# Hybrid attention and retention block followed by a feed-forward layer

A Trainium2 kernel in raw Bass, and a series of changes to it. Each change is traced through the code, then its result is given.

The kernel normalises the input, runs eight attention and eight retention heads, adds their projection to the stream `xs`, and then runs a feed-forward layer as 16 pairs of Strassen-style block products. The sync engine loads weight slabs into five `raw` slots; `raw_plan` chooses each slot and the `slab_lo` count (for the first loads a `lo_done` count) at which its earlier tenant has been read. For each slab the scalar engine copies a high part into a three-slab ring (`hi_slab`, `slab_hi`), the vector engine subtracts to get the low part (`lo_slab`, `slab_lo`), and the tensor engine multiplies and counts `slab_used`. Each pair has 11 steps, `R1` to `P4`. The slabs "a", "b", "d" and "e" are also summed in place by `sum_slabs`, which counts `summed`, and `hi_slab` waits for those counts before it reads a summed slab.

## The inputs

The reference program's inputs, by name, type and shape:

~~~text
x: float32 [1, 256, 2048]
norm1_g: float32 [1, 2048]
w_in: float32 [1, 2048, 7168]
ret_norm_g: float32 [1, 1024]
q_norm_g: float32 [1, 128]
k_norm_g: float32 [1, 128]
rel_bias: float32 [1, 8, 192]
w_out: float32 [1, 2048, 2048]
norm2_g: float32 [1, 2048]
w_ff1: float32 [1, 2048, 8192]
w_ff2: float32 [1, 8192, 2048]
~~~

## The kernel

This version passes the check below. Parts that the changes do not touch are left out, as marked.

~~~python
from contextlib import ExitStack
import numpy as np
import concourse.bass as bass
from concourse import mybir
P = 128
D_MODEL, SEQ, CHUNK = 2048, 256, 64
HEADS, HD = 8, 128
D_FF = 4 * D_MODEL
REL_CLIP = 128
EPS, GN_EPS = 1e-6, 1e-5
ROPE_BASE = 10000.0
MT = SEQ // P
KT = D_MODEL // P
N_ATT, N_RET, N = 3 * HD, 4 * HD, 512
SLAB_KT = 4
SLABS = KT // SLAB_KT
PIECES = 8
PIECE_KT = KT // PIECES
SLOTS = 4
AHEAD = 2
OUT_GROUPS = D_MODEL // N
WARM_UP = 13
FF_ROUNDS = D_FF // D_MODEL
G_OUT = 2 * HEADS
SCORE_COLS = SEQ + P
G_LAST = G_OUT + OUT_GROUPS - 2
RING = 3
RAW = 5
FORMS = 11
A11, A12, A22, S1, S2N, S3N, S4, REST = 0, 1, 2, 3, 4, 5, 6, 7
PAIRS = 4 * FF_ROUNDS
STEPS = 11
R1, Q1, R2, P5, R3, P6, R4, Q2, P7, P3, P4 = range(STEPS)
MIX_ORDER = list(range(HEADS, 2 * HEADS)) + list(range(HEADS))
GV_NORM1, GV_NORM2, GV_RET, GV_Q, GV_K = 0, KT, 2 * KT, 2 * KT + HEADS, 2 * KT + HEADS + 1
GV = GV_K + 1
def hybrid_block(nc, x, x_cols, w_att, w_ret, w_out, w_up, w_down, gains, rel_windows, rope_cos, rope_sin, decay, out):
    f32, f32r = mybir.dt.float32, mybir.dt.float32r
    ALU, ACT, AX = mybir.AluOpType, mybir.ActivationFunctionType, mybir.AxisListType
    with ExitStack() as ctx:
        def sb(name, shape, dt=f32):
            return ctx.enter_context(nc.sbuf_tensor(name, shape, dt))
        def sem(name):
            return ctx.enter_context(nc.semaphore(name))
        base = (nc.sbuf_base + 31) // 32 * 32
        arena = sb("arena", [P, 204 * 256])
        def at(name, kb, shape, dt=f32):
            return nc.alloc_sbuf_tensor_at(name, shape, dt, offset=base + int(kb * 1024))
# ... lines 49 to 119 left out
        acc = [[ctx.enter_context(nc.psum_tensor(f"acc{p}{m}", [P, N], f32)) for m in range(MT)] for p in range(2)]
        bankA, bankB, bankC, bankD = [ctx.enter_context(nc.psum_tensor(f"bank{b}", [P, N], f32)) for b in "ABCD"]
# ... lines 122 to 174 left out
        r_qT_ok = sem("r_qT_ok")
        r_kT_ok = sem("r_kT_ok")
        r_scores = sem("r_scores")
        r_sT_ok = sem("r_sT_ok")
        r_y = sem("r_y")
        r_st_ok = sem("r_st_ok")
        r_mv_ok = sem("r_mv_ok")
        r_ve_ok = sem("r_ve_ok")
        r_rs_ok = sem("r_rs_ok")
        r_eg_ok = sem("r_eg_ok")
        r_eg1_ok = sem("r_eg1_ok")
        r_sg_ok = sem("r_sg_ok")
        r_gate_ok = sem("r_gate_ok")
        r_z_ok = sem("r_z_ok")
        r_zn_ok = sem("r_zn_ok")
        r_ZT = sem("r_ZT")
        r_mix_hi = sem("r_mix_hi")
        r_mix_lo = sem("r_mix_lo")
        slab_used = sem("slab_used")
        half_used = sem("half_used")
        slab_hi = sem("slab_hi")
        slab_lo = sem("slab_lo")
        raw_in = [sem(f"raw_in{r}") for r in range(RAW)]
        summed = sem("summed")
        q1_ok = sem("q1_ok")
        u1_ok = sem("u1_ok")
        u2_ok = sem("u2_ok")
        u3_ok = sem("u3_ok")
        v4_ok = sem("v4_ok")
        xs_ok = sem("xs_ok")
        up_ok = sem("up_ok")
        x_tr = sem("x_tr")
        x_stage = sem("x_stage")
        x_mix = sem("x_mix")
        hF_hi_ok = sem("hF_hi_ok")
        hF_lo_ok = sem("hF_lo_ok")
        relu_ok = sem("relu_ok")
        hid_ok = sem("hid_ok")
        hid_tr = sem("hid_tr")
        d_stage = sem("d_stage")
        d_mix = sem("d_mix")
        dF_hi_ok = sem("dF_hi_ok")
        dF_lo_ok = sem("dF_lo_ok")
        stored = sem("stored")
        def piece_cols(n):
            return PIECE_KT * n
        def piece(buffer, q, first, last):
            start = q % SLOTS * PIECE_KT * N
            return buffer[:, start + first:start + last]
        def tile_cols(m):
            return slice(m * P, (m + 1) * P)
        def kind(p):
            return "R" if p < 0 else "UUDD"[p % 4]
        def weights(p):
            if p < 0:
                return w_out, OUT_GROUPS - 2
            g, c = p // 4, 2 * (p % 2)
            return (w_up, 4 * g + c) if kind(p) == "U" else (w_down, 4 * g + c)
        def sources(p):
            order = []
            if p <= PAIRS:
                order += [(p - 1, "R1")]
                order += [(p, "a"), (p, "b")] if p < PAIRS else []
                order += [(p - 1, "R2")]
                order += [(p, "d")] if p < PAIRS else []
                order += [(p - 1, "R3"), (p - 1, "R4")]
                order += [(p, "e")] if p < PAIRS else []
            return order
        LAST_READ = {"R1": R1, "R2": R2, "R3": R3, "R4": R4, "a": P4, "b": P7, "d": P3, "e": P7}
        def raw_plan():
            free = {4: (-5, 0), 0: (-4, 2), 1: (-3, 4), 2: (-2, 6), 3: (-1, 8)}
            uses = {r: 0 for r in range(RAW)}
            plan = {}
            for p in range(PAIRS + 1):
                for owner, name in sources(p):
                    r = min(free, key=lambda r: free[r][0])
                    uses[r] += 1
                    plan[owner, name] = (r, 16 * uses[r], free[r])
                    free[r] = (STEPS * p + LAST_READ[name], None)
            return plan
        PLAN = raw_plan()
        SLAB_OF = {"a": (0, 0), "b": (1, 0), "e": (0, 1), "d": (1, 1), "R1": (0, 2), "R2": (0, 3), "R3": (1, 2), "R4": (1, 3)}
        SLAB_OF_OUT = {"R1": (1, 0), "R2": (1, 1), "R3": (1, 2), "R4": (1, 3)}
        READ_AT = {Q1: "a", P5: "a", P6: "a", P4: "a", P7: "b", P3: "d", Q2: "e", R1: "R1", R2: "R2", R3: "R3", R4: "R4"}
        SLABS_ALL = STEPS * PAIRS + 4
        def step_of(s):
            if s < STEPS * PAIRS:
                return s // STEPS, s % STEPS
            return PAIRS, (R1, R2, R3, R4)[s - STEPS * PAIRS]
        def slab_no(p, step):
            return STEPS * p + step if p < PAIRS else STEPS * PAIRS + (R1, R2, R3, R4).index(step)
        def raw_of(s):
            p, step = step_of(s)
            name = READ_AT[step]
            return PLAN[p - 1 if name[0] == "R" else p, name]
        def ring(s):
            return slice((s + 2) % RING * SLAB_KT * N, ((s + 2) % RING + 1) * SLAB_KT * N)
        def bank_read(engine, p, n):
            if kind(p) == "U":
                engine.wait_ge(up_ok, 8 * (p // 4) + 4 * (p % 4) + n + 1)
            elif kind(p) == "D":
                engine.wait_ge(acc_read_dve, added(p) + n + 1)
            else:
                engine.wait_ge(acc_read_dve, 2 * (OUT_GROUPS - 2) + n + 1)
        def added(p):
            return 2 * OUT_GROUPS + 4 * (2 * (p // 4) + p % 4 - 2)
        block = ctx.enter_context(nc.Block())
        @block.sync
        def _(sp):
            def load_slab(g, s, src, n):
                if not isinstance(g, int) or g > 0:
                    sp.wait_ge(lo_done, 8 * g - 8 + 2 * s + 2)
                sp.dma_start(raw[:, s, 0:SLAB_KT * n], src).then_inc(slab_in[s], 16)
            def load_group(g, table, index, n):
                for s in range(SLABS):
                    load_slab(g, s, table[bass.ds(index * (SLABS * P) + s * P, P), :], n)
            half_x, half_w = PIECE_KT * SEQ, PIECE_KT * N_ATT
            x_pieces = x_cols.rearrange("p k t -> p (k t)")
            for q in range(PIECES):
                s, o = q // 2, q % 2
                sp.dma_start(xc[s][:, o * half_x:(o + 1) * half_x],
                             x_pieces[:, q * half_x:(q + 1) * half_x]).then_inc(xc_in[q], 16)
                sp.dma_start(raw[:, s, o * half_w:(o + 1) * half_w],
                             w_att[s * P:(s + 1) * P, o * half_w:(o + 1) * half_w]).then_inc(
                                 slab_in[s] if o else half_in[s], 16)
                if q == 0:
                    sp.dma_start(gv[:], gains).then_inc(gains_in, 16)
            x_rows = x.rearrange("b (m p) d -> p (b m) d", p=P)
            for c in range(OUT_GROUPS):
                sp.dma_start(xs[:, :, c * N:(c + 1) * N], x_rows[:, :, c * N:(c + 1) * N]).then_inc(x_in[c], 16)
                if c == 0:
                    load_slab(1, 0, w_ret[0:P, :], N_RET)
            load_slab(1, 1, w_ret[P:2 * P, :], N_RET)
            load_slab(1, 2, w_ret[2 * P:3 * P, :], N_RET)
            sp.dma_start(bias[:], rel_windows).then_inc(bias_in, 16)
            load_slab(1, 3, w_ret[3 * P:4 * P, :], N_RET)
            sp.dma_start(cosb[:], rope_cos.rearrange("(m p) d -> p m d", p=P)).then_inc(rope_in, 16)
            sp.dma_start(sinb[:], rope_sin.rearrange("(m p) d -> p m d", p=P)).then_inc(rope_in, 16)
            sp.wait_ge(xc_lo, KT // 2)
            sp.dma_start(dec[:], decay).then_inc(decay_in, 16)
            with sp.Fori(1, HEADS) as h:
                load_group(2 * h, w_att, h, N_ATT)
                load_group(2 * h + 1, w_ret, h, N_RET)
            for c in range(OUT_GROUPS - 1):
                load_group(G_OUT + c, w_out, c, N)
            for p in range(PAIRS + 1):
                for owner, name in sources(p):
                    table, first = weights(owner)
                    c, k = SLAB_OF[name] if owner >= 0 else SLAB_OF_OUT[name]
                    r, _, (after, pieces) = PLAN[owner, name]
                    if pieces:
                        sp.wait_ge(lo_done, 8 * G_LAST + pieces)
                    elif after >= 0:
                        sp.wait_ge(slab_lo, after + 1)
                    row = ((first + c) * SLABS + k) * P
                    sp.dma_start(raw[:, r, :], table[row:row + P, :]).then_inc(raw_in[r], 16)
            out_rows = out.rearrange("b (m p) d -> p (b m) d", p=P)
            for c in range(4):
                for m in range(MT):
                    sp.wait_ge(acc_read_dve, added(PAIRS - 2 + c // 2) + 2 * (c % 2) + m + 1)
                    sp.dma_start(out_rows[:, m, c * N:(c + 1) * N], xs[:, m, c * N:(c + 1) * N]).then_inc(stored, 16)
            sp.wait_ge(stored, 4 * MT * 16)
        @block.gpsimd
        def _(pool):
            nc.gpsimd.memset(neg_half[:], -0.5).then_inc(half_ok, 1)
            nc.gpsimd.memset(ident[:], 0.0).then_inc(zeroed, 1)
            pool.wait_ge(zeroed, 1)
            nc.gpsimd.affine_select(out=ident[:], in_=ident[:], compare_op=ALU.not_equal, fill=1.0, base=0,
                                    pattern=[[-1, P]], channel_multiplier=1).then_inc(ident_ok, 1)
            pool.wait_ge(half_ok, 1)
            pool.wait_ge(me_ok, 1)
            nc.gpsimd.tensor_tensor(rstd1[:], me[:], neg_half[:, 0:MT], ALU.pow).then_inc(rstd1_ok, 1)
            pool.wait_ge(bias_in, 16)
            nc.gpsimd.memset(bias[0:CHUNK, :, P + CHUNK:2 * P], -1e30).then_inc(mask_ok, 1)
            def att_power(h):
                pool.wait_ge(a_ms_ok, h + 1)
                nc.gpsimd.tensor_tensor(a_rs[:], a_ms[:], neg_half[:], ALU.pow).then_inc(a_rs_ok, 1)
            def ret_power(h):
                pool.wait_ge(r_ve_ok, h + 1)
                nc.gpsimd.tensor_tensor(r_rs[:], r_ve[:], neg_half[:, 0:MT], ALU.pow).then_inc(r_rs_ok, 1)
            with pool.Fori(0, HEADS) as h:
                att_power(h)
                ret_power(h)
            pool.wait_ge(me2_ok, 1)
            nc.gpsimd.tensor_tensor(rstd2[:], me2[:], neg_half[:, 0:MT], ALU.pow).then_inc(rstd2_ok, 1)
        @block.tensor
        def _(pe):
            def group(g, par, hi, lo, order, n, acc_free, work):
                for j in range(PIECES):
                    pe.wait_ge(lo_done, 8 * g + j + 1)
                    for m in range(MT):
                        if j == 0:
                            acc_free(m)
                        for t in range(PIECE_KT):
                            k = order[PIECE_KT * j + t]
                            first, last = (j == 0 and t == 0), (j == PIECES - 1 and t == PIECE_KT - 1)
                            wh = piece(w_hi, j, t * n, (t + 1) * n)
                            wl = piece(w_lo, j, t * n, (t + 1) * n)
                            o = acc[par][m][:, 0:n]
                            nc.tensor.matmul(o, hi[:, k, tile_cols(m)], wh, start=first, stop=False)
                            nc.tensor.matmul(o, hi[:, k, tile_cols(m)], wl, start=False, stop=False)
                            mm = nc.tensor.matmul(o, lo[:, k, tile_cols(m)], wh, start=False, stop=last)
                        if j == PIECES - 1 and m == 0:
                            mm.then_inc(m0_done, 1)
                    mm.then_inc(piece_used, 1)
                    for f in work.get(j, ()):
                        f()
            def free_by_act(groups):
                return lambda m: pe.wait_ge(acc_read_act, 2 * groups + m + 1)
            def free_by_dve(groups):
                return lambda m: pe.wait_ge(acc_read_dve, 2 * groups + m + 1)
            def unused(m):
                pass
# ... lines 388 to 405 left out
            def att_pv(h):
                pe.wait_ge(a_pT_ok, h + 1)
                nc.tensor.matmul(bankC[:, 0:SEQ], ap_[:, 0, 2 * HD:3 * HD], a_pT[:, 0:SEQ], start=True, stop=False)
                nc.tensor.matmul(bankC[:, P:SEQ], ap_[:, 1, 2 * HD:3 * HD], a_pT[:, SEQ:SEQ + P],
                                 start=False, stop=True).then_inc(a_pv, 1)
            def ret_T(h):
                pe.wait_ge(r_qk_ok, h + 1)
# ... lines 413 to 423 left out
            def ret_y(h):
# ... lines 425 to 427 left out
                nc.tensor.matmul(bankC[:, P:SEQ], r_sT[:, P:SEQ], v[0], start=True, stop=False)
                nc.tensor.matmul(bankC[:, P:SEQ], r_sT[:, SEQ:SEQ + P], v[1], start=False, stop=True).then_inc(r_y, 1)
            def ret_ZT(h):
                pe.wait_ge(r_zn_ok, h + 1)
# ... lines 432 to 434 left out
            def att_work(h):
                return {4: [lambda: att_T(h)], 5: [lambda: att_scores(h)], 7: [lambda: att_PT(h)]}
            def ret_work(h):
                return {0: [lambda: att_pv(h)], 3: [lambda: ret_T(h)], 4: [lambda: ret_scores(h)],
                        5: [lambda: ret_y(h)], 7: [lambda: ret_ZT(h)]}
# ... lines 440 to 465 left out
            for c in range(OUT_GROUPS - 1):
                free = [free_by_act(G_OUT - 2), free_by_act(G_OUT - 1), free_by_dve(0)][c]
                group(G_OUT + c, c % 2, zT_hi, zT_lo, MIX_ORDER, N, free,
                      work if c == 0 else {1: [lambda: x_blocks(c - 1)]})
            def product(p, step, hi, lo, form, bank, alone):
                s = slab_no(p, step)
                pe.wait_ge(slab_lo, s + 1)
                wh, wl = w_hi[:, ring(s)], w_lo[:, ring(s)]
                for t in range(SLAB_KT):
                    cols = slice(t * N, (t + 1) * N)
                    nc.tensor.matmul(bank[:], hi[:, form, tile_cols(t)], wh[:, cols], start=t == 0, stop=False)
                    nc.tensor.matmul(bank[:], hi[:, form, tile_cols(t)], wl[:, cols], start=False, stop=False)
                    mm = nc.tensor.matmul(bank[:], lo[:, form, tile_cols(t)], wh[:, cols], start=False,
                                          stop=alone and t == SLAB_KT - 1)
                mm.then_inc(slab_used, 1)
            def rest(p, step, hi, lo, form, banks, opens, closes):
                s = slab_no(p, step)
                pe.wait_ge(slab_lo, s + 1)
                wh, wl = w_hi[:, ring(s)], w_lo[:, ring(s)]
                for m in range(MT):
                    for t in range(SLAB_KT):
                        cols = slice(t * N, (t + 1) * N)
                        nc.tensor.matmul(banks[m][:], hi[:, form + m, tile_cols(t)], wh[:, cols],
                                         start=opens[m] and t == 0, stop=False)
                        nc.tensor.matmul(banks[m][:], hi[:, form + m, tile_cols(t)], wl[:, cols], start=False, stop=False)
                        mm = nc.tensor.matmul(banks[m][:], lo[:, form + m, tile_cols(t)], wh[:, cols], start=False,
                                              stop=closes and t == SLAB_KT - 1)
                    if closes and m == 0:
                        mm.then_inc(half_used, 1)
                mm.then_inc(slab_used, 1)
            def rest_out(step, j):
                s = slab_no(0, step)
                pe.wait_ge(slab_lo, s + 1)
                wh, wl = w_hi[:, ring(s)], w_lo[:, ring(s)]
                for m in range(MT):
                    if j == 0:
                        pe.wait_ge(acc_read_dve, 2 * (OUT_GROUPS - 3) + m + 1)
                    bank = (bZ, bW)[m]
                    for t in range(SLAB_KT):
                        k = MIX_ORDER[SLAB_KT * j + t]
                        cols = slice(t * N, (t + 1) * N)
                        nc.tensor.matmul(bank[:], zT_hi[:, k, tile_cols(m)], wh[:, cols], start=j == 0 and t == 0, stop=False)
                        nc.tensor.matmul(bank[:], zT_hi[:, k, tile_cols(m)], wl[:, cols], start=False, stop=False)
                        mm = nc.tensor.matmul(bank[:], zT_lo[:, k, tile_cols(m)], wh[:, cols], start=False,
                                              stop=j == SLABS - 1 and t == SLAB_KT - 1)
                    if j == SLABS - 1 and m == 0:
                        mm.then_inc(half_used, 1)
                mm.then_inc(slab_used, 1)
            def hid_blocks(u, second):
                g = u // 4
                for m in range(MT):
                    n = 4 * (u % 4) + 2 * second + m
                    pe.wait_ge(hid_ok, 8 * g + n + 1)
                    if n < 2 and g == 0:
                        pe.wait_ge(x_stage, 2 * OUT_GROUPS)
                    elif n < 2:
                        pe.wait_ge(dF_lo_ok, FORMS * g)
                    elif n < 6:
                        pe.wait_ge(d_stage, 4 * g + n - 1)
                    else:
# ... lines 526 to 529 left out
            for p in range(PAIRS + 1):
                prev, g = p - 1, p // 4
                up, live = kind(p) == "U", p < PAIRS
                hi, lo = (hF_hi, hF_lo) if up else (dF_hi, dF_lo)
                was_up = kind(prev) == "U"
                hi_, lo_ = (hF_hi, hF_lo) if was_up else (dF_hi, dF_lo)
                def forms(n):
                    if up:
                        pe.wait_ge(hF_lo_ok, n)
                    else:
                        pe.wait_ge(dF_lo_ok, FORMS * g + n)
                def rest_forms(n):
                    if was_up:
                        pe.wait_ge(hF_lo_ok, n)
                    else:
                        pe.wait_ge(dF_lo_ok, FORMS * (prev // 4) + n)
                if prev < 0:
                    rest_out(R1, 0)
                else:
                    rest_forms(9)
                    rest(p, R1, hi_, lo_, REST, (bH, bY), (False, False), False)
                if live:
                    forms(1)
                    if p > 0:
                        pe.wait_ge(u2_ok, p)
                    product(p, Q1, hi, lo, A11, bX, True)
                if prev < 0:
                    x_blocks(OUT_GROUPS - 2)
                    rest_out(R2, 1)
                else:
                    rest_forms(11)
                    rest(p, R2, hi_, lo_, REST + 2, (bH, bY), (False, False), True)
                if live:
                    forms(3)
                    if p > 0:
                        pe.wait_ge(v4_ok, p)
                    product(p, P5, hi, lo, S1, bF, True)
                if prev < 0:
                    rest_out(R3, 2)
                else:
                    bank_read(pe, prev - 1, 3)
                    rest(p, R3, hi_, lo_, REST, (bZ, bW), (False, True), False)
                if live:
                    forms(6)
                    pe.wait_ge(q1_ok, p + 1)
                    product(p, P6, hi, lo, S2N, bX, True)
                if was_up:
                    hid_blocks(prev, 0)
                if prev < 0:
                    rest_out(R4, 3)
                else:
                    rest(p, R4, hi_, lo_, REST + 2, (bZ, bW), (False, False), True)
                if live:
                    forms(7)
                    bank_read(pe, prev, 0)
                    product(p, Q2, hi, lo, A12, bH, False)
                    pe.wait_ge(u1_ok, p + 1)
                    product(p, P7, hi, lo, S3N, bX, True)
                    bank_read(pe, prev, 2)
                    product(p, P3, hi, lo, S4, bZ, False)
                    if was_up:
                        hid_blocks(prev, 1)
                    if prev < 0:
                        x_blocks(OUT_GROUPS - 1)
                    bank_read(pe, prev, 1)
                    product(p, P4, hi, lo, A22, bY, False)
        @block.scalar
        def _(act):
            def hi_piece(g, q, n):
                if isinstance(g, int) and g == 0:
                    act.wait_ge(slab_in[q // 2] if q % 2 else half_in[q // 2], 16)
                elif q % 2 == 0:
                    act.wait_ge(slab_in[q // 2], 16 * g + 16)
                if not isinstance(g, int) or 8 * g + q >= SLOTS:
                    act.wait_ge(piece_used, 8 * g + q + 1 - SLOTS)
                nc.scalar.activation(piece(w_hi, q, 0, PIECE_KT * n),
                                     raw[:, q // 2, (q % 2) * PIECE_KT * n:(q % 2 + 1) * PIECE_KT * n],
                                     ACT.Copy).then_inc(hi_done, 1)
            def group(g, n, n_next, work):
                for j in range(PIECES):
                    if j + AHEAD < PIECES:
                        hi_piece(g, j + AHEAD, n)
                    elif n_next:
                        hi_piece(g + 1, j + AHEAD - PIECES, n_next)
                    for f in work.get(j, ()):
                        f()
# ... lines 616 to 622 left out
            def att_proj(h):
                act.wait_ge(rstd1_ok, 1)
                for m in range(MT):
                    evacuate(2 * h, 0, m, ap_[:, m, :], ACT.Copy, rstd1[:, m:m + 1])
# ... lines 627 to 634 left out
            def att_qT(h):
                act.wait_ge(a_T, h + 1)
                nc.scalar.activation(a_qT[:], bankA[:, 0:SEQ], ACT.Copy, scale=gq[:, 0:1]).then_inc(a_qT_ok, 1)
# ... lines 638 to 642 left out
            def att_pT(h):
                act.wait_ge(a_PT, h + 1)
                nc.scalar.activation(a_pT[:], bankD[:, 0:SCORE_COLS], ACT.Copy).then_inc(a_pT_ok, 1)
            def att_mix(h):
                act.wait_ge(a_pv, h + 1)
                nc.scalar.activation(zT_hi[:, HEADS + h, :], bankC[:, 0:SEQ], ACT.Copy).then_inc(a_mix_hi, 1)
            def ret_proj(h):
                for m in range(MT):
                    evacuate(2 * h + 1, 1, m, rp[:, m, :], ACT.Copy, rstd1[:, m:m + 1])
            def ret_exp(h):
                act.wait_ge(acc_read_act, 4 * h + 4)
                nc.scalar.activation(r_eg[:], rp[:, :, 3 * HD:4 * HD], ACT.Exp, scale=-1.0).then_inc(r_eg_ok, 1)
            def ret_qT(h):
                act.wait_ge(r_T, h + 1)
                nc.scalar.activation(r_qT[:], bankA[:, 0:SEQ], ACT.Copy).then_inc(r_qT_ok, 1)
# ... lines 658 to 663 left out
            def ret_mix(h):
                act.wait_ge(r_ZT, h + 1)
                nc.scalar.activation(zT_hi[:, h, :], bankA[:, 0:SEQ], ACT.Copy,
                                     scale=gv[:, bass.ds(h + GV_RET, 1)]).then_inc(r_mix_hi, 1)
            def att_work(h):
                return {0: [lambda: att_proj(h)], 1: [lambda: att_squares(h)], 4: [lambda: att_qT(h)],
                        6: [lambda: att_exp(h)], 7: [lambda: att_pT(h)]}
            def ret_work(h):
                return {0: [lambda: ret_proj(h), lambda: att_mix(h)], 2: [lambda: ret_exp(h)],
                        3: [lambda: ret_qT(h)], 6: [lambda: ret_scale(h)], 7: [lambda: ret_mix(h)]}
# ... lines 674 to 686 left out
            def squares(m, c, sums, before, spare=junk[:]):
                if before:
                    act.wait_ge(squared, before)
                nc.scalar.activation(spare, xs[:, m, c * N:(c + 1) * N], ACT.Square, scale=D_MODEL ** -0.5,
                                     accum_out=sums[:, m, c:c + 1]).then_inc(squared, 1)
            def x_squares():
                for c in range(OUT_GROUPS):
                    act.wait_ge(x_in[c], 16)
                    squares(0, c, ss, c)
            work[PIECES - 1] = [x_squares]
            group(0, N_ATT, N_RET, work)
            act.wait_ge(gq_ok, 1)
            with act.Fori(0, HEADS - 1) as i:
                group(2 * i + 1, N_RET, N_ATT, att_work(i))
                group(2 * i + 2, N_ATT, N_RET, ret_work(i))
            group(G_OUT - 1, N_RET, N, att_work(HEADS - 1))
            work = ret_work(HEADS - 1)
            work = {0: work[0] + work[2], 1: work[3], 4: work[6], 5: work[7]}
            group(G_OUT, N, N, work)
            def hi_slab(s):
                if s >= SLABS_ALL:
                    return
                p, step = step_of(s)
                r, loaded, _ = raw_of(s)
                if step in (P5, P6, P7, P4):
                    act.wait_ge(summed, 4 * p + (P5, P6, P7, P4).index(step) + 1)
                else:
                    act.wait_ge(raw_in[r], loaded)
                if s == 1:
                    act.wait_ge(piece_used, 8 * G_LAST + 6)
                elif s == 2:
                    act.wait_ge(piece_used, 8 * G_LAST + 8)
                elif s >= RING:
                    act.wait_ge(slab_used, s - RING + 1)
                nc.scalar.activation(w_hi[:, ring(s)], raw[:, r, :], ACT.Copy).then_inc(slab_hi, 1)
            def x_hi_of(form, src):
                nc.scalar.activation(hF_hi[:, form, :], src, ACT.Copy).then_inc(hF_hi_ok, 1)
            def x_forms_first():
                act.wait_ge(x_stage, 1)
                x_hi_of(A11, sx[:, 0, :])
                act.wait_ge(x_mix, 1)
                x_hi_of(S3N, sx[:, 4, :])
            def x_forms_second():
                act.wait_ge(x_mix, 2)
                x_hi_of(S1, sx[:, 1, :])
                x_hi_of(A12, sx[:, 2, :])
                x_hi_of(A22, sx[:, 3, :])
                act.wait_ge(x_mix, 3)
                x_hi_of(S2N, sx[:, 0, :])
                act.wait_ge(x_mix, 4)
                x_hi_of(S4, sx[:, 2, :])
            def x_rest(c):
                for m in range(MT):
                    act.wait_ge(x_stage, 2 * c + m + 1)
                    x_hi_of(REST + 2 * (c - 2) + m, sx[:, 3 + m if c == 2 else m, :])
            def stream_squares(c):
                act.wait_ge(acc_read_dve, 2 * c + 2)
                for m in range(MT):
                    squares(m, c, ss2, OUT_GROUPS + MT * c + m, hid[:, 0, :])
# ... lines 746 to 748 left out
            def relu(u, m, second):
                n = 8 * (u // 4) + 4 * (u % 4) + 2 * second + m
                act.wait_ge(up_ok, n + 1)
                nc.scalar.activation(hid[:, m, :], hid[:, m, :], ACT.Relu, scale=rstd2[:, m:m + 1]).then_inc(relu_ok, 1)
# ... lines 753 to 756 left out
            def keep_q1(p):
                act.wait_ge(slab_used, slab_no(p, Q1) + 1)
                if p > 0:
                    bank_read(act, p - 1, 0)
                nc.scalar.activation(q1[:], bX[:], ACT.Copy).then_inc(q1_ok, 1)
            def stage(u, n):
                act.wait_ge(hid_tr, 8 * (u // 4) + n + 1)
                nc.scalar.activation(sd[:, n, :], bT[n % 2][:], ACT.Copy).then_inc(d_stage, 1)
            def d_hi(form, src):
                nc.scalar.activation(dF_hi[:, form, :], src, ACT.Copy).then_inc(dF_hi_ok, 1)
            def d_rest(u, n):
                act.wait_ge(hid_tr, 8 * (u // 4) + 4 + n + 1)
                d_hi(REST + n, bT[n % 2][:])
# ... lines 770 to 835 left out
        def _(dve):
# ... lines 837 to 842 left out
            def group(g, n, n_next, work):
                for j in range(PIECES):
                    if j + AHEAD < PIECES:
                        lo_piece(g, j + AHEAD, n)
                    elif n_next:
                        lo_piece(g + 1, j + AHEAD - PIECES, n_next)
                    for f in work.get(j, ()):
                        f()
            def att_mean_squares(h):
                dve.wait_ge(a_ss_ok, h + 1)
                nc.vector.tensor_scalar(a_ms[:], a_ss[:], EPS, None, ALU.add).then_inc(a_ms_ok, 1)
            def att_norm(h):
                dve.wait_ge(a_rs_ok, h + 1)
# ... lines 856 to 865 left out
            def att_bias_max(h):
# ... lines 867 to 869 left out
                nc.vector.tensor_tensor(a_s[:, 0:P], bankC[:, 0:P], hb[:, P:2 * P], ALU.add)
                nc.vector.tensor_tensor(a_s[:, P:P + SEQ], bankC[:, P:P + SEQ], hb, ALU.add).then_inc(a_s_ok, 1)
                dve.wait_ge(a_s_ok, h + 1)
                nc.vector.tensor_reduce(a_mx[:, 0:1], a_s[:, 0:P], AX.X, ALU.max)
# ... lines 874 to 901 left out
            def ret_rotated(h):
                dve.wait_ge(r_cs_ok, h + 1)
                nc.vector.tensor_tensor(r_qk[:], r_c[:], r_s[:], ALU.add).then_inc(r_qk_ok, 1)
            def ret_kT(h):
                dve.wait_ge(r_T, h + 1)
                nc.vector.tensor_copy(r_kT[:], bankB[:, 0:SEQ]).then_inc(r_kT_ok, 1)
            def ret_sigmoid(h):
                dve.wait_ge(r_eg_ok, h + 1)
                nc.vector.tensor_scalar(r_eg1[:], r_eg[:], 1.0, None, ALU.add).then_inc(r_eg1_ok, 1)
                dve.wait_ge(r_eg1_ok, h + 1)
                nc.vector.reciprocal(r_sg[:], r_eg1[:]).then_inc(r_sg_ok, 1)
# ... lines 913 to 918 left out
            def ret_norm(h):
# ... lines 920 to 929 left out
                dve.wait_ge(r_mv_ok, h + 1)
                nc.vector.tensor_scalar(r_ve[:], r_mv[:, :, 1], GN_EPS, None, ALU.add).then_inc(r_ve_ok, 1)
                dve.wait_ge(r_gate_ok, h + 1)
                for m in range(MT):
# ... lines 934 to 943 left out
            def att_work(h):
                return {2: [lambda: att_mean_squares(h)], 3: [lambda: att_norm(h)], 4: [lambda: att_kT(h)],
                        5: [lambda: att_bias_max(h)], 6: [lambda: att_probs(h)]}
# ... lines 947 to 963 left out
            def x_mean_squares():
                for c in range(OUT_GROUPS):
                    dve.wait_ge(x_in[c], 16)
                    cols = xs[:, 1, c * N:(c + 1) * N]
                    nc.vector.tensor_tensor_reduce(rp[:, c % MT, :], cols, cols, 1.0 / D_MODEL, 0.0,
                                                   ALU.mult, ALU.add, ss[:, 1, c:c + 1]).then_inc(squared_dve, 1)
                    if c:
                        dve.wait_ge(squared_dve, c)
                dve.wait_ge(squared_dve, OUT_GROUPS)
                dve.wait_ge(squared, OUT_GROUPS)
                nc.vector.tensor_reduce(ms[:], ss[:], AX.X, ALU.add).then_inc(ms_ok, 1)
                dve.wait_ge(ms_ok, 1)
                nc.vector.tensor_scalar(me[:], ms[:], EPS, None, ALU.add).then_inc(me_ok, 1)
            for j in range(PIECES):
                if j + AHEAD < PIECES:
# ... lines 979 to 990 left out
            def add_to_stream(g, par, c):
                for m in range(MT):
# ... lines 993 to 996 left out
                    cols = xs[:, m, c * N:(c + 1) * N]
                    nc.vector.tensor_tensor(cols, acc[par][m][:], cols, ALU.add).then_inc(acc_read_dve, 1)
            def lo_slab(s):
                if s >= SLABS_ALL:
                    return
                r = raw_of(s)[0]
                dve.wait_ge(slab_hi, s + 1)
                nc.vector.tensor_tensor(w_lo[:, ring(s)], raw[:, r, :], w_hi[:, ring(s)].bitcast(f32),
                                        ALU.subtract).then_inc(slab_lo, 1)
            def sum_slabs(p, into, other, fresh):
                r, q = PLAN[p, into][0], PLAN[p, other][0]
                for name in fresh:
                    dve.wait_ge(raw_in[PLAN[p, name][0]], PLAN[p, name][1])
                nc.vector.tensor_tensor(raw[:, r, :], raw[:, r, :], raw[:, q, :], ALU.add).then_inc(summed, 1)
            def x_stage_block(n, slot):
                c, m = n // 2, n % 2
# ... lines 1013 to 1021 left out
            def x_mix_of(dst, a, b, op):
                nc.vector.tensor_tensor(sx[:, dst, :], sx[:, a, :], sx[:, b, :], op).then_inc(x_mix, 1)
# ... lines 1024 to 1044 left out
            def x_stage_rest(c):
                for m in range(MT):
                    x_stage_block(2 * c + m, 3 + m if c == 2 else m)
            def x_rest(c):
                for m in range(MT):
                    x_lo_of(8 + 2 * (c - 2) + m, REST + 2 * (c - 2) + m, 3 + m if c == 2 else m)
# ... lines 1051 to 1053 left out
            def stream_mean_squares():
                dve.wait_ge(squared, OUT_GROUPS + MT * OUT_GROUPS)
                nc.vector.tensor_reduce(ms2[:], ss2[:], AX.X, ALU.add).then_inc(ms2_ok, 1)
                dve.wait_ge(ms2_ok, 1)
                nc.vector.tensor_scalar(me2[:], ms2[:], EPS, None, ALU.add).then_inc(me2_ok, 1)
            def bank_done(p, m, second):
                s = slab_no(p + 1, R4 if second else R2)
# ... lines 1061 to 1064 left out
            def up_sum(p, m, second):
# ... lines 1066 to 1071 left out
                bank = ((bH, bY), (bZ, bW))[second][m]
                nc.vector.tensor_tensor(hid[:, m, :], bank[:], other[:], ALU.add).then_inc(up_ok, 1)
            def add_products(p, m, second):
                c = 2 * (p % 2) + second
                cols = xs[:, m, c * N:(c + 1) * N]
                other, ready = (((q1, q1_ok), (u1, u2_ok)), ((u3, u3_ok), (v4, v4_ok)))[second][m]
                dve.wait_ge(ready, p + 1)
                nc.vector.tensor_tensor(cols, other[:], cols, ALU.add).then_inc(xs_ok, 1)
            def add_bank(p, m, second):
                c = 2 * (p % 2) + second if p >= 0 else OUT_GROUPS - 1
                cols = xs[:, m, c * N:(c + 1) * N]
                bank_done(p, m, second)
                if p >= 0:
                    dve.wait_ge(xs_ok, added(p) - 2 * OUT_GROUPS + 2 * second + m + 1)
                bank = ((bH, bY), (bZ, bW))[second][m]
                nc.vector.tensor_tensor(cols, bank[:], cols, ALU.add).then_inc(acc_read_dve, 1)
            def sum_u1(p):
                dve.wait_ge(slab_used, slab_no(p, P6) + 1)
                dve.wait_ge(q1_ok, p + 1)
                nc.vector.tensor_tensor(u1[:], bX[:], q1[:], ALU.add).then_inc(u1_ok, 1)
            def sum_u3(p):
                dve.wait_ge(u1_ok, p + 1)
                nc.vector.tensor_tensor(u3[:], bF[:], u1[:], ALU.subtract).then_inc(u3_ok, 1)
            def sum_u2(p):
                dve.wait_ge(slab_used, slab_no(p, P7) + 1)
                nc.vector.tensor_tensor(u1[:], bX[:], u1[:], ALU.add).then_inc(u2_ok, 1)
            def sum_v4(p):
                dve.wait_ge(u2_ok, p + 1)
                nc.vector.tensor_tensor(v4[:], bF[:], u1[:], ALU.subtract).then_inc(v4_ok, 1)
# ... lines 1101 to 1104 left out
            def d_mix_of(dst, a, b, op):
                nc.vector.tensor_tensor(dst, a, b, op).then_inc(d_mix, 1)
            for p in range(PAIRS + 1):
# ... lines 1108 to 1126 left out
                else:
                    sum_u2(prev)
                sum_slabs(p, "a", "b", ["b"])
                lo_slab(s + 2)
                if prev == 0:
# ... lines 1132 to 1140 left out
                if second_up:
                    d_lo(g, 4, A12, sd[:, 2, :])
                    d_lo(g, 5, A22, sd[:, 3, :])
                    dve.wait_ge(d_mix, 4 * g + 2)
                    d_mix_of(sd[:, 0, :], sd[:, 1, :], sd[:, 0, :], ALU.subtract)
                sum_slabs(p, "a", "d", ["d"])
                lo_slab(s + 4)
                if p == 0:
                    x_stage_rest(OUT_GROUPS - 2)
                    x_rest(OUT_GROUPS - 2)
                if second_up:
                    d_lo(g, 6, S2N, sd[:, 0, :])
                    dve.wait_ge(d_mix, 4 * g + 3)
                    d_mix_of(sd[:, 2, :], sd[:, 2, :], sd[:, 0, :], ALU.add)
                if kept == "D":
                    add_products(prev, 0, 0)
                    add_products(prev, 1, 0)
                lo_slab(s + 5)
                if second_up:
                    d_lo(g, 7, S4, sd[:, 2, :])
                if kept == "U":
                    up_sum(prev, 0, 0)
                    up_sum(prev, 1, 0)
                if kept == "D":
                    add_bank(prev, 0, 0)
                    add_bank(prev, 1, 0)
                sum_slabs(p, "b", "d", [])
                lo_slab(s + 6)
                lo_slab(s + 7)
                sum_slabs(p, "a", "e", ["e"])
                if kept == "D":
                    add_products(prev, 0, 1)
                    add_products(prev, 1, 1)
                sum_u1(p)
                lo_slab(s + 8)
                if kept == "U":
                    up_sum(prev, 0, 1)
                else:
                    add_bank(prev, 0, 1)
                lo_slab(s + 9)
                if kept == "U":
                    up_sum(prev, 1, 1)
                else:
                    add_bank(prev, 1, 1)
                if first_up:
                    d_lo(g, 1, A11, sd[:, 0, :])
                    d_mix_of(sd4[:], sd[:, 0, :], sd[:, 1, :], ALU.subtract)
                if second_up:
                    d_lo(g, 8, REST, bT[0][:])
                    d_lo(g, 9, REST + 1, bT[1][:])
                lo_slab(s + 10)
                if first_up:
                    d_lo(g, 2, S3N, sd4[:])
                lo_slab(s + 11)
# ... lines 1195 to 1212 left out
def slabs(w, order=range(KT)):
    t = w.reshape(KT, P, -1)[list(order)].reshape(SLABS, SLAB_KT, P, -1)
    return t.transpose(0, 2, 1, 3).reshape(SLABS * P, -1)
def kernel(x, norm1_g, w_in, ret_norm_g, q_norm_g, k_norm_g, rel_bias, w_out, norm2_g, w_ff1, w_ff2):
    import concourse.bacc as bacc
    from concourse.bass_utils import run_bass_kernel_spmd as run
    x = np.asarray(x)
    w = np.asarray(w_in)[0].reshape(D_MODEL, 7, HEADS, HD)
    head = lambda first, last, h: w[:, first:last, h, :].reshape(D_MODEL, -1)
    up, down = np.asarray(w_ff1)[0], np.asarray(w_ff2)[0]
    vectors = [np.asarray(v)[0].reshape(-1, P).T for v in (norm1_g, norm2_g, ret_norm_g, q_norm_g, k_norm_g)]
# ... lines 1224 to 1244 left out
    args = [nc.dram_tensor(n, a.shape, mybir.dt.from_np(a.dtype), kind="ExternalInput").ap()
            for n, a in arrays.items()]
    args.append(nc.dram_tensor("out", x.shape, mybir.dt.from_np(x.dtype), kind="ExternalOutput").ap())
# ... lines 1248 to 1250 left out
~~~

## The check

Each version is built for the chip and then run in the instruction-level simulator with its race detector on. The run must end, and the outputs must be finite and agree with the reference within bounds. A version can fail by a data race (a PSUM bank conflict among them), a semaphore race, a deadlock, NaN or inf, wrong values, a read of memory that it has not written, or a refusal by the build. The simulator fills memory that was never written with NaN and refuses most reads of bytes that still belong to an earlier tile.

## Change 1, to the kernel above

~~~diff
--- before.py
+++ after.py
@@ -196,6 +196,8 @@
         slab_lo = sem("slab_lo")
         raw_in = [sem(f"raw_in{r}") for r in range(RAW)]
         summed = sem("summed")
+        b_summed = sem("b_summed")
+        e_summed = sem("e_summed")
         q1_ok = sem("q1_ok")
         u1_ok = sem("u1_ok")
         u2_ok = sem("u2_ok")
@@ -240,7 +242,7 @@
                 order += [(p - 1, "R3"), (p - 1, "R4")]
                 order += [(p, "e")] if p < PAIRS else []
             return order
-        LAST_READ = {"R1": R1, "R2": R2, "R3": R3, "R4": R4, "a": P4, "b": P7, "d": P3, "e": P7}
+        LAST_READ = {"R1": R1, "R2": R2, "R3": R3, "R4": R4, "a": P4, "b": P7, "d": P3, "e": Q2}
         def raw_plan():
             free = {4: (-5, 0), 0: (-4, 2), 1: (-3, 4), 2: (-2, 6), 3: (-1, 8)}
             uses = {r: 0 for r in range(RAW)}
@@ -355,8 +357,21 @@
             with pool.Fori(0, HEADS) as h:
                 att_power(h)
                 ret_power(h)
+            def add_slabs(p):
+                table, first = weights(p)
+                pool.wait_ge(summed, 2 * p + 1)
+                row = ((first + 1) * SLABS + 1) * P
+                nc.gpsimd.dma_start(raw[:, PLAN[p, "b"][0], :], table[row:row + P, :],
+                                    accum_op=ALU.add).then_inc(b_summed, 16)
+                pool.wait_ge(slab_lo, slab_no(p, P6) + 1)
+                row = (first * SLABS + 1) * P
+                nc.gpsimd.dma_start(raw[:, PLAN[p, "a"][0], :], table[row:row + P, :],
+                                    accum_op=ALU.add).then_inc(e_summed, 16)
+            add_slabs(0)
             pool.wait_ge(me2_ok, 1)
             nc.gpsimd.tensor_tensor(rstd2[:], me2[:], neg_half[:, 0:MT], ALU.pow).then_inc(rstd2_ok, 1)
+            for p in range(1, PAIRS):
+                add_slabs(p)
         @block.tensor
         def _(pe):
             def group(g, par, hi, lo, order, n, acc_free, work):
@@ -708,8 +723,12 @@
                     return
                 p, step = step_of(s)
                 r, loaded, _ = raw_of(s)
-                if step in (P5, P6, P7, P4):
-                    act.wait_ge(summed, 4 * p + (P5, P6, P7, P4).index(step) + 1)
+                if step in (P5, P6):
+                    act.wait_ge(summed, 2 * p + (P5, P6).index(step) + 1)
+                elif step == P7:
+                    act.wait_ge(b_summed, 16 * p + 16)
+                elif step == P4:
+                    act.wait_ge(e_summed, 16 * p + 16)
                 else:
                     act.wait_ge(raw_in[r], loaded)
                 if s == 1:
@@ -1164,10 +1183,8 @@
                 if kept == "D":
                     add_bank(prev, 0, 0)
                     add_bank(prev, 1, 0)
-                sum_slabs(p, "b", "d", [])
                 lo_slab(s + 6)
                 lo_slab(s + 7)
-                sum_slabs(p, "a", "e", ["e"])
                 if kept == "D":
                     add_products(prev, 0, 1)
                     add_products(prev, 1, 1)
~~~

The sums of slab "d" into "b" and "e" into "a" move from `sum_slabs` to accumulating DMAs in `add_slabs`, with new semaphores, and "e" is released at `Q2`. Two things are to be checked: whether each DMA into `raw` follows the last read of the old contents and completes before `hi_slab` reads the sum, and whether every slot wait in the new `PLAN` can be met safely.

For pair `p` the remaining `sum_slabs` calls bring `summed` to 2p + 1, after "b" is read into "a", and then to 2p + 2. `pool.wait_ge(summed, 2 * p + 1)` therefore holds the DMA into "b" until that read is over. The DMA into "a" waits for `slab_lo` at 11p + 6, which `lo_slab` of `P6` gives after `slab_hi`, so both engines have read the old "a". `hi_slab` waits for 16p + 16 of `b_summed` at `P7` and of `e_summed` at `P4`; the Trainium skill's page "DMA: Bandwidth & Descriptors" says that the full 16 means all data landed. Each sum is ordered on both sides.

`Q2` is now the last read of the "e" slot, so 11p + 8 frees it. From pair 1 on, the loads R1, a, b, R2, d wait for the preceding pair's `R4`, `Q2`, `P7`, `P3`, `P4`; R3, R4, e wait for the same pair's `R1`, `R2`, `R3`. The four loads of the trip after the last pair wait for that pair's `R4`, `Q2`, `P7`, `P3`. The loads feeding those slabs stand earlier on the sync queue. `add_slabs(0)` precedes the `me2_ok` wait. Every slot wait can be met, after the last reader.

Verdict: it passes the check.

Result: the version passed the check.

## Change 2, to the kernel above

~~~diff
--- before.py
+++ after.py
@@ -1164,10 +1164,8 @@
                 if kept == "D":
                     add_bank(prev, 0, 0)
                     add_bank(prev, 1, 0)
-                sum_slabs(p, "b", "d", [])
                 lo_slab(s + 6)
                 lo_slab(s + 7)
-                sum_slabs(p, "a", "e", ["e"])
                 if kept == "D":
                     add_products(prev, 0, 1)
                     add_products(prev, 1, 1)
~~~

The vector engine no longer calls `sum_slabs` for "d" into "b" or for "e" into "a". Two things are to be checked: whether `summed` still reaches each count of the form `4 * p + index + 1` that `hi_slab` waits for, and whether the `raw` slots read at `P7` and `P4` hold the sums which those products need.

`sum_slabs` ends in `.then_inc(summed, 1)`, and its calls per pair fall from four to two, "b" into "a" and "d" into "a". In pair 0 these bring `summed` to 2. `hi_slab(8)`, step `P7`, waits for 3. The next call is pair 1's `sum_slabs(p, "a", "b", ["b"])`, one trip later and behind pair 0's `lo_slab(s + 8)`. That `lo_slab` waits for `slab_hi` at 9, and the ninth increment is `hi_slab(8)` itself. The Trainium skill's page "PSUM — Partial Sum Buffer" calls the VectorE queue strict FIFO, so the sum cannot overtake. The circle is closed: `summed` 3 needs slab 8's low part, which needs its high part, which needs `summed` 3. `slab_lo` stays at 8; the tensor engine's `P7` product and the load of pair 1's "a" both wait for 9.

At `P7` slot 1 would hold "b" without "d", and at `P4` slot 0 would hold "a" without "e", so those products would be wrong. This second fault is never reached, because the scalar engine stops before reading slab 8.

Verdict: it deadlocks.

Result: the version deadlocked.

~~~text
DeadlockException: Deadlock detected!
simulate(): machine quiescent with 42 timeline(s) still parked — deadlock:
  core 0 I-1871: parked on DeviceAcquire { device: Engine { engine: PE, component: WAIT_STAGE }, role: OTHER, parts: DeviceParts { mask: 65535, mode: 0 } }
  core 0 I-1871: parked on SemWait { wait: SyncWait { sync_type: semaphore, id: 188, ant_name: Some("slab_lo"), wait_mode: sem_ge_imm, wait_value: Some(9), wait_reg: None }, receive_overhead_ns: 29 }
  core 0 I-1872: parked on DeviceAcquire { device: Engine { engine: PE, component: WAIT_STAGE }, role: OTHER, parts: DeviceParts { mask: 65535, mode: 0 } }
  core 0 I-1873: parked on DeviceAcquire { device: Engine { engine: PE, component: WAIT_STAGE }, role: OTHER, parts: DeviceParts { mask: 65535, mode: 0 } }
[cut]
~~~

## Change 3, to the kernel above

~~~diff
--- before.py
+++ after.py
@@ -560,17 +560,20 @@
                     rest_forms(11)
                     rest(p, R2, hi_, lo_, REST + 2, (bH, bY), (False, False), True)
                 if live:
-                    forms(3)
+                    forms(P5)
                     if p > 0:
                         pe.wait_ge(v4_ok, p)
                     product(p, P5, hi, lo, S1, bF, True)
+                    forms(Q2)
+                    bank_read(pe, prev, 0)
+                    product(p, Q2, hi, lo, A12, bH, False)
                 if prev < 0:
                     rest_out(R3, 2)
                 else:
                     bank_read(pe, prev - 1, 3)
                     rest(p, R3, hi_, lo_, REST, (bZ, bW), (False, True), False)
                 if live:
-                    forms(6)
+                    forms(P6)
                     pe.wait_ge(q1_ok, p + 1)
                     product(p, P6, hi, lo, S2N, bX, True)
                 if was_up:
~~~

The change issues a `Q2` product right after `P5`, leaves the later one in place, and writes two `forms` counts as step names. Two things are to be checked: whether the slab of `Q2` can reach the three-slab ring before the tensor engine has used those of `R3`, `P6` and `R4`, and whether `slab_used` and `bH` remain right with `Q2` issued at both places.

In pair 0 the steps `R1`, `Q1`, `R2` and `P5` are slabs 0 to 3, so `slab_used` is 4 when the inserted `Q2` comes. `Q2` is slab 7, and `product` begins with `pe.wait_ge(slab_lo, s + 1)`, a wait for 8. The eighth increment is `lo_slab(7)`, which waits for `slab_hi` at 8. That needs `hi_slab(7)`, which first passes `act.wait_ge(slab_used, s - RING + 1)`, a wait for 5. The fifth `slab_used` would come from this `Q2` product itself, and `R3` is issued after it. High parts for slabs 4 to 6 need at most 4, so `slab_lo` ends at 7. The tensor engine waits for slab 7, and slab 7 waits for the tensor engine.

Two `Q2` products would also make 12 `slab_used` increments for 11 slabs, freeing ring slots one product early, and the second, with `start=t == 0`, would restart `bH`. `forms(P6)` asks for 5, though S2N is the sixth form copied by the scalar engine's `x_hi_of` calls. All of this lies behind the first inserted product, which deadlocks.

Verdict: it deadlocks.

Result: the version deadlocked.

~~~text
DeadlockException: Deadlock detected!
simulate(): machine quiescent with 44 timeline(s) still parked — deadlock:
  core 0 I-1792: parked on DeviceAcquire { device: Engine { engine: PE, component: WAIT_STAGE }, role: OTHER, parts: DeviceParts { mask: 65535, mode: 0 } }
  core 0 I-1792: parked on SemWait { wait: SyncWait { sync_type: semaphore, id: 188, ant_name: Some("slab_lo"), wait_mode: sem_ge_imm, wait_value: Some(8), wait_reg: None }, receive_overhead_ns: 29 }
  core 0 I-1793: parked on DeviceAcquire { device: Engine { engine: PE, component: WAIT_STAGE }, role: OTHER, parts: DeviceParts { mask: 65535, mode: 0 } }
  core 0 I-1794: parked on DeviceAcquire { device: Engine { engine: PE, component: WAIT_STAGE }, role: OTHER, parts: DeviceParts { mask: 65535, mode: 0 } }
[cut]
~~~
